# A change to a kernel

A Trainium2 kernel in Tile. Each change is traced through the code before it is run; then its result is given, and at the end why.

## The inputs

From the reference program:

~~~python
D_MODEL = 1024
BATCH = 1
SEQ = 512
DEPTH = 1
HEAD_DIM = 64
FOX_HEADS = 8
FOX_WIDTH = FOX_HEADS * HEAD_DIM
DIFF_HEADS = 4
DIFF_QK_WIDTH = DIFF_HEADS * 2 * HEAD_DIM
DIFF_V_DIM = 2 * HEAD_DIM
DIFF_V_WIDTH = DIFF_HEADS * DIFF_V_DIM
IN_WIDTH = 3 * FOX_WIDTH + FOX_HEADS + 2 * DIFF_QK_WIDTH + DIFF_V_WIDTH + 2 * D_MODEL
MEM_LEN = 256
CROSS_HEADS = 4
CROSS_WIDTH = CROSS_HEADS * HEAD_DIM
N_GROUPS = 4
EXPERTS_PER_GROUP = 8
N_EXPERTS = N_GROUPS * EXPERTS_PER_GROUP
TOP_K = 2
D_FF_EXPERT = 512
MOE_BLOCK = 256
Q_BLOCK = 128
ROPE_THETA = 10000.0
NORM_EPS = 1e-6
SUBLN_EPS = 1e-5
FGATE_BIAS_INIT = 3.0
kernel_name = 'hybrid_fox_diffattn_hmoe_block'
~~~

The reference program's inputs, by name, type and shape:

~~~text
x: float32 [1, 512, 1024]
mem: float32 [1, 256, 1024]
positions: int32 [1, 512]
g_mix: float32 [1, 1024]
w_in: float32 [1, 1024, 5128]
b_fgate: float32 [1, 8]
w_branch_a: float32 [1, 512, 1024]
w_branch_b: float32 [1, 512, 1024]
w_out: float32 [1, 1024, 1024]
lambda_q1: float32 [1, 64]
lambda_k1: float32 [1, 64]
lambda_q2: float32 [1, 64]
lambda_k2: float32 [1, 64]
g_diff_sub: float32 [1, 128]
g_cross: float32 [1, 1024]
g_mem: float32 [1, 1024]
w_cq: float32 [1, 1024, 256]
w_ckv: float32 [1, 1024, 512]
w_co: float32 [1, 256, 1024]
g_ffn: float32 [1, 1024]
w_group: float32 [1, 1024, 4]
b_group: float32 [1, 4]
w_expert: float32 [1, 1024, 32]
b_expert: float32 [1, 32]
w_exp_gate: float32 [1, 32, 1024, 512]
w_exp_up: float32 [1, 32, 1024, 512]
w_exp_down: float32 [1, 32, 512, 1024]
g_final: float32 [1024]
~~~

## The kernel

This version passes the check below. Parts that the changes do not touch are left out, as marked.

~~~python
import math
from contextlib import ExitStack
from fractions import Fraction
import concourse.bass as bass
import concourse.tile as tile
from concourse import mybir
from concourse.bass import ds
from concourse._compat import with_exitstack
F32 = mybir.dt.float32
F32R = mybir.dt.float32r
BF = mybir.dt.bfloat16
I32 = mybir.dt.int32
AF = mybir.ActivationFunctionType
OP = mybir.AluOpType
AX = mybir.AxisListType
P = 128
D = 1024
S = 512
NT = S // P
KD = D // P
MEM = 256
NE = 32
CAP = 64
QUAD = 4
NEG = -1.0e30
NPG = 18
NLD = 3
NPG2 = 4
RING = 15
EARLY = {10: "Z", 11: "Y"}
FF = 512
LAM0 = 0.8 - 0.6 * math.exp(-0.0)
@with_exitstack
def tile_hybrid_block(
    ctx: ExitStack,
    tc: tile.TileContext,
    x, mem, w_branch_a, w_branch_b, w_out, g_mem, w_cq, w_ckv, w_co, x_t, w_inp, small_a, small_b, small_c, w_gu, w_dn, out,
):
    nc = tc.nc
    V, A, PE, G = nc.vector, nc.scalar, nc.tensor, nc.gpsimd
    cp = ctx.enter_context(tc.tile_pool(name="cp", bufs=1))
    pgp = ctx.enter_context(tc.tile_pool(name="pgp", bufs=NPG))
    ps = ctx.enter_context(tc.tile_pool(name="ps", bufs=1, space=bass.MemoryType.PSUM))
    ctx.enter_context(tc.manual_schedule())
    wstack, cstack = ExitStack(), ExitStack()
    c2 = cstack.enter_context(tc.tile_pool(name="c2", bufs=1, side="right"))
    c1 = wstack.enter_context(tc.tile_pool(name="c1", bufs=1))
    wk = wstack.enter_context(tc.tile_pool(name="wk", bufs=2))
    def page(shape, dt, name):
        return pgp.tile(list(shape), dt, name=name, tag="pg")
    bufs = {"w": 7, "pt": 5, "xn": 3, "tiny": 32, "ld": NLD}
    def work(shape, dt, name, tag="w"):
        return wk.tile(list(shape), dt, name=name, tag=tag, bufs=bufs[tag])
    def half(shape, dt, name):
        return work(shape, dt, name, "pt")
    def big(name, shape=(P, D), dt=F32, tag="xn"):
        return work(shape, dt, name, tag)
    def tiny(shape, name, dt=F32):
        return work(shape, dt, name, "tiny")
    def bank(name, tag):
        return ps.tile([P, 512], F32, name=name, tag=tag, bufs={"a": 2, "s": 4, "y": 2}[tag])
    def bcast(ap, n):
        return bass.AP(tensor=ap.tensor, offset=ap.offset, ap=[[0, P], [1, n]])
    xv = x[0].rearrange("(t p) d -> p t d", p=P)
    X = [page([P, 2, D], F32, f"x{i}") for i in range(2)]
    def xt(t):
        return X[t // 2][:, t % 2]
    def gvec(src, name, tag="xn"):
        t = big(name, tag=tag)
        nc.sync.dma_start(t, bcast(src, D))
        return t
    sma = c1.tile([P, 409], F32, name="sma")
    nc.scalar.dma_start(sma, small_a)
    gm, gcc, bf, invf, gsub = (sma[:, a:b] for a, b in ((0, 8), (8, 16), (16, 24), (24, 56), (376, 377)))
    lamv = sma[:, 56:312].rearrange("p (i c) -> p i c", c=64)
    lg_r = sma[:, 312:376].rearrange("p (k c) -> p k c", c=8)
    pos_i = sma[:, 377:381].bitcast(I32)
    A.preload_act_table_set("natural_log_exp_and_others")
    XT = []
    def xt_load(t):
        XT.append(big(f"xT{t}", (P, KD, P)))
        nc.sync.dma_start(XT[t].rearrange("p k s -> p (k s)"), x_t[t])
    xt_load(0)
    class Stream:
        def __init__(self):
            self.spec, self.raw, self.hl = [], {}, {}
            self.loaded = self.done = self.next = 0
            self.lazy = False
            self.pool = set(range(12, 64)) - {57, 59}
            self.scale, self.new, self.land, self.ahead = {}, {}, {}, {}
        def add(self, src, k, n):
            self.spec.append((src, k, n))
            return len(self.spec) - 1
        def load(self, upto):
            while self.loaded < min(upto, 2 * len(self.spec), self.done + self.ahead.get(self.loaded // 2, NLD)):
                i, j = divmod(self.loaded, 2)
                src, k, n = self.spec[i]
                sl = slice(j * k // 2, (j + 1) * k // 2)
                if i in self.land:
                    if j == 0:
                        self.land[i] = page([P, k, n], F32, f"wr{i}")
                    raw = self.land[i][:, sl]
                else:
                    raw = work([P, k // 2, n], F32, f"wr{i}{j}", "ld")
                self.raw[self.loaded] = raw
                nc.sync.dma_start(raw, src[:, sl])
                if i in self.scale:
                    G.tensor_tensor(raw, raw, self.scale[i][:, sl, None].to_broadcast([P, k // 2, n]), op=OP.mult)
                self.loaded += 1
        def split(self, upto):
            while self.done < min(upto, 2 * len(self.spec)):
                i, j = divmod(self.done, 2)
                self.load(self.done + 1)
                _, k, n = self.spec[i]
                if j == 0:
                    self.hl[i] = [self.new.get((i, u), page)([P, k, n], F32R, f"w{u}{i}") for u in "hl"]
                hi, lo = self.hl[i]
                sl = slice(j * k // 2, (j + 1) * k // 2)
                split(hi[:, sl], lo[:, sl], self.raw[self.done], G if self.done in self.pool else V)
                self.done += 1
                self.load(self.done + 4)
        def use(self, i, j=0):
            self.split(2 * i + 1 + j)
            self.next = 2 * i + 3 + j
            if not self.lazy:
                self.more()
            return self.hl[i]
        def more(self):
            self.split(self.next)
    def split(hi, lo, src, E=V):
        A.activation(hi, src, AF.Copy)
        E.tensor_tensor(lo, src, hi.bitcast(F32), op=OP.subtract)
    W = Stream()
    def wcols(col):
        return W.add(w_inp[(col - 8 * (col > 1536)) // 256].rearrange("p (k n) -> p k n", k=KD), KD, 256)
    c_fv = [0, 0]
    c_fq, c_fk, c_dq, c_dk, c_dv = [0, 0], [0, 0], [0, 0], [0, 0], [0, 0]
    c_fv[0] = wcols(1024)
    c_fq[0] = wcols(0)
    c_fk[0] = wcols(512)
    c_fv[1] = wcols(1280)
    c_fq[1] = wcols(256)
    c_fk[1] = wcols(768)
    c_dq[0] = wcols(1544)
    c_dk[0] = wcols(2056)
    c_dv[0] = wcols(2568)
    c_dq[1] = wcols(1800)
    c_dk[1] = wcols(2312)
    c_dv[1] = wcols(2824)
    W.load(2)
    xt_load(1)
    nc.sync.dma_start(X[0], xv[:, 0:2])
    xt_load(2)
    W.load(3)
    jp = c1.tile([P, P], F32, name="jp")
    G.iota(jp, pattern=[[1, P]], base=0, channel_multiplier=-1, allow_small_or_imprecise_dtypes=True)
    identf = cp.tile([P, P], F32, name="identf")
    V.tensor_scalar(identf, jp, 0.0, None, op0=OP.is_equal)
    epsd = cp.tile([P, 1], F32, name="epsd")
    G.memset(epsd, 1e-6)
    onesf = c1.tile([P, P], F32, name="onesf")
    G.memset(onesf, 1.0)
    onesb = c2.tile([P, P], BF, name="onesb")
    G.memset(onesb, 1.0)
    smc = cp.tile([P, 2 * KD], F32, name="smc")
    gfc, gfn = smc[:, 0:KD], smc[:, KD:2 * KD]
    smb = c2.tile([P, KD * 36 + 36], F32, name="smb")
    wr = smb[:, 0:KD * 36].rearrange("p (k c) -> p k c", c=36)
    br = smb[:, KD * 36:]
    rT = c1.tile([P, NT], F32, name="rT")
    RT = c1.tile([P, S], F32, name="RT")
# ... lines 172 to 186 left out
    def newton(yf, v, name, y2=None):
        t = tiny([P, 1], f"{name}_t")
        V.scalar_tensor_tensor(t, yf, v, yf, op0=OP.mult, op1=OP.mult)
        V.tensor_scalar(t, t, -0.5, 1.5, op0=OP.mult, op1=OP.add)
        y2 = tiny([P, 1], f"{name}_z") if y2 is None else y2
        V.tensor_tensor(y2, yf, t, op=OP.mult)
        return y2
# ... lines 194 to 212 left out
    def t4(dst, src, n=4):
        for j in range(n):
            PE.transpose(dst[:, j * P:(j + 1) * P], src[:, j * P:(j + 1) * P], identf)
    def mm3(o, lh, ll, rh, rl, first, last):
        PE.matmul(o, lh, rh, start=first, stop=False)
        PE.matmul(o, lh, rl, start=False, stop=False)
        PE.matmul(o, ll, rh, start=False, stop=last)
    def gemm(o, nk, lh, ll, rh, rl):
        for k in range(nk):
            mm3(o, lh(k), ll(k), rh(k), rl(k), k == 0, k == nk - 1)
    HH = [page([P, 4, S], F32R, f"hh{q}") for q in range(2)]
    HL = [page([P, 4, S], F32R, f"hl{q}") for q in range(2)]
    def hk(H, k, sl=slice(0, S)):
        return H[k // 4][:, k % 4, sl]
    fv = page([P, NT, 512], F32, "fv")
    def nat_unit(chunk, t, dst, d0, name, nt=1, tag="a"):
        wh, wl = W.use(chunk, t // 2)
        o = bank(f"{name}p{t}", tag)
        for i in range(nt):
            sl = slice((t + i) * P, (t + i + 1) * P)
            gemm(o[:, 256 * i:256 * i + 256], KD, lambda k: hk(HH, k, sl), lambda k: hk(HL, k, sl),
                 lambda k: wh[:, k, :], lambda k: wl[:, k, :])
        def evac():
            for i in range(nt):
                A.activation(dst[:, t + i, d0:d0 + 256], o[:, 256 * i:256 * i + 256], AF.Copy, scale=rT[:, t + i:t + i + 1])
        return evac
    def t_unit(chunk, j, evac, name):
        wh, wl = W.use(chunk, j)
        o = bank(f"{name}p{j}", "a")
        sl = slice(j * P, (j + 1) * P)
        gemm(o, KD, lambda k: wh[:, k, sl], lambda k: wl[:, k, sl], lambda k: hk(HH, k), lambda k: hk(HL, k))
        return lambda: evac(j, o)
    def h_split(t, qs=(0, 1)):
        sl = slice(t * P, (t + 1) * P)
        for q in qs:
            split(HH[q][:, :, sl], HL[q][:, :, sl], XT[t][:, 4 * q:4 * q + 4])
    def h_gain(t, E, k0=0, n=KD):
        v = XT[t][:, k0:k0 + n]
        E.tensor_tensor(v, v, gm[:, k0:k0 + n, None].to_broadcast([P, n, P]), op=OP.mult)
    def h_stat(t):
        rms_stat(xt(t), f"nx{t}", out=rT[:, t:t + 1])
# ... lines 254 to 256 left out
    W.lazy = True
# ... lines 258 to 264 left out
    for t in range(NT):
        evs.append(nat_unit(c_fv[0], t, fv, 0, "fv0", tag="as"[t // 2]))
        if t + 1 < NT:
            h_split(t + 1)
# ... lines 269 to 283 left out
    W.lazy = False
    lg = c1.tile([P, KD, 16], F32R, name="lg")
# ... lines 286 to 299 left out
    def fox_unit(c, w, j):
        if c not in fqk:
            fqk[c] = [page([P, 2, 2, S], F32R, f"fqk{c}{u}") for u in "hl"]
        h, l = (t[:, w, j] for t in fqk[c])
        sc = 0.125 if w == 0 else 1.0
        def evac(j, o):
            v = work([P, S], F32, f"fn{w}{c}{j}")
            V.tensor_tensor(v, o, RT, op=OP.mult)
            A.activation(h, v, AF.Copy, scale=sc)
            V.scalar_tensor_tensor(l, v, sc, h.bitcast(F32), op0=OP.mult, op1=OP.subtract)
        return t_unit((c_fq, c_fk)[w][c], j, evac, f"f{'qk'[w]}{c}")
# ... lines 311 to 328 left out
    trif = c1.tile([P, P], F32, name="trif")
    V.tensor_scalar(trif, jp, 0.0, None, op0=OP.is_ge)
    identb = c1.tile([P, P], BF, name="identb")
    V.tensor_scalar(identb, jp, 0.0, None, op0=OP.is_equal)
    maskb = c1.tile([P, P], BF, name="maskb")
    V.tensor_scalar(maskb, jp, 0.0, NEG, op0=OP.is_gt, op1=OP.mult)
    ltb = c2.tile([P, P], BF, name="ltb")
    V.tensor_scalar(ltb, jp, 0.0, None, op0=OP.is_ge)
    cT = big("cT", (64, S), F32R)
    jm = c1.tile([64, 8], F32, name="jm")
    G.iota(jm, pattern=[[-1, 8]], base=0, channel_multiplier=1, allow_small_or_imprecise_dtypes=True)
    jm2 = c1.tile([64, 8], F32, name="jm2")
    V.tensor_scalar(jm2, jm, 0.0, -1.0, op0=OP.is_equal, op1=OP.mult)
    V.tensor_scalar(jm, jm, 32.0, -1.0, op0=OP.is_equal, op1=OP.mult)
    sel8 = c1.tile([64, 8], F32R, name="sel8")
# ... lines 344 to 351 left out
    cq = c1.tile([P, NT, 8], F32, name="cq")
# ... lines 353 to 361 left out
    def cut(v, nbits):
        m, e = math.frexp(v)
        s = 2.0 ** (nbits - e)
        return math.floor(v * s) / s
    rot = {}
    def scratch(i):
        return rot["sc"][:, i].rearrange("p (t f) -> p t f", f=32)
    def rotary_angles():
# ... lines 370 to 377 left out
        MAGIC = 1.5 * 2.0 ** 23
# ... lines 379 to 400 left out
        def horner(coefs, r):
            G.tensor_scalar(r, z2, coefs[-1], coefs[-2], op0=OP.mult, op1=OP.add)
            for c in reversed(coefs[:-2]):
                G.tensor_tensor(r, r, z2, op=OP.mult)
                G.tensor_scalar(r, r, c, None, op0=OP.add)
            return r
# ... lines 407 to 419 left out
    def rotary_spread():
        r = big("rot", (P, 2, S))
        for i, nm in enumerate("cs"):
            pt = bank("pt4" + nm, "s")
            t4(pt, rot["d4" + nm].rearrange("p t a b -> p (t a b)"))
            V.tensor_tensor(r[:, i], pt, RT, op=OP.mult)
        rot["cos"], rot["sin"] = r[:, 0], r[:, 1]
    lam = c1.tile([P, 1], F32, name="lam")
    gs8 = c1.tile([P, 1], F32, name="gs8")
    def lam_calc():
        V.tensor_scalar(gs8, gsub, 1.0 - LAM0, None, op0=OP.mult)
        es = []
        for i in range(2):
            lj = work([P, 64], F32, f"lj{i}")
            l = tiny([P, 1], f"l{i}")
            V.tensor_tensor_reduce(lj, lamv[:, 2 * i], lamv[:, 2 * i + 1], 1.0, 0.0, OP.mult, OP.add, l)
            e = tiny([P, 1], f"e{i}")
            A.activation(e, l, AF.Exp)
            es.append(e)
        V.scalar_tensor_tensor(lam, es[0], LAM0, es[1], op0=OP.add, op1=OP.subtract)
    YAH = page([P, 4, S], F32R, "yah")
    YAL = page([P, 4, S], F32R, "yal")
    def qk_mm(banks, rows, d, j, q0, n):
        for u, w in ((0, 0), (0, 1), (1, 0)):
            for o, r0 in zip(banks, rows):
                r = slice(r0, r0 + 64)
                PE.matmul(o[:, 0:n], d[u][r, 0, j, q0:q0 + P], d[w][r, 1, j, 0:n], start=(u + w == 0), stop=False)
    class Fox:
        state = {}
        def __init__(self, pr, b):
            self.pr, self.b, self.n = pr, b, (b + 1) * P
        def prep(self):
            st = Fox.state[self.pr] = {"cb": big(f"cb{self.pr}", (P, 2, S))}
            for i in range(2):
                o = bank(f"cbp{self.pr}{i}", "s")
                h = 2 * self.pr + i
                PE.matmul(o, sel8[:, h:h + 1].to_broadcast([64, P]), cT, start=True, stop=True)
                A.activation(st["cb"][:, i, :], o, AF.Copy)
        def scores(self):
            pr, b, n = self.pr, self.b, self.n
            d = fqk[pr // 2]
            self.banks = [bank(f"sf{pr}{b}{i}", "s") for i in range(2)]
            qk_mm(self.banks, [0, 64], d, pr % 2, b * P, n)
            for i in range(2):
                PE.matmul(self.banks[i][:, b * P:n], identb, maskb, start=False, stop=True)
# ... lines 465 to 481 left out
        def combine(self):
            ri = tiny([P, 2], f"ri{self.pr}{self.b}")
            V.reciprocal(ri, self.ls)
            for i in range(2):
                p = self.p[i][:, 0:self.n]
                V.tensor_scalar(p, p, ri[:, i:i + 1], None, op0=OP.mult)
        def trans(self):
            self.tb = [bank(f"tf{self.pr}{self.b}{i}", "s") for i in range(2)]
            for i in range(2):
                t4(self.tb[i], self.p[i], self.b + 1)
        def copy(self):
            self.pt = []
            for i in range(2):
                r = half([P, S], F32, f"pf{self.pr}{self.b}{i}")
                (V.tensor_copy if i == 0 else A.copy)(r[:, 0:self.n], self.tb[i][:, 0:self.n])
                self.pt.append(r)
        def av(self):
            pr, b = self.pr, self.b
# ... lines 500 to 512 left out
    swp = c1.tile([P, P], F32R, name="swp")
    def swap_matrix():
        for i in range(4):
            sl = slice(32 * i, 32 * i + 32)
            sg = 1.0 if i % 2 else -1.0
            V.tensor_scalar(swp[:, sl], jp[:, sl], 32.0 * sg, sg, op0=OP.is_equal, op1=OP.mult)
    def rope_unit(g, w, j):
# ... lines 520 to 523 left out
        def evac(j, o):
# ... lines 525 to 527 left out
            def rest():
                sw = bank(nm + "s", "a")
                PE.matmul(sw, swp, h, start=True, stop=False)
                PE.matmul(sw, swp, l, start=False, stop=True)
                b1 = work([P, S], F32, nm + "b")
                V.tensor_tensor(b1, sw, rot["sin"], op=OP.mult)
                V.tensor_tensor(a1, a1, b1, op=OP.add)
                split(h, l, a1)
            late.append(rest)
        return t_unit((c_dq, c_dk)[w][g], j, evac, f"d{'qk'[w]}{g}")
    YB = {}
    class Diff:
        state = {}
        def __init__(self, g, b):
            self.g, self.b, self.n = g, b, (b + 1) * P
        def scores(self):
            g, b, n = self.g, self.b, self.n
            d = dqk[g]
            self.banks = [bank(f"sd{g}{b}{i}", "s") for i in range(4)]
            for j in range(2):
                qk_mm(self.banks[2 * j:2 * j + 2], [0, 64], d, j, b * P, n)
            for i in range(4):
                PE.matmul(self.banks[i][:, b * P:n], identb, maskb, start=False, stop=True)
        def soft(self):
            g, b, n = self.g, self.b, self.n
            mx = tiny([P, 4], f"dx{g}{b}")
            bi = tiny([P, 4], f"db{g}{b}")
            ls = tiny([P, 4], f"dl{g}{b}")
            p = []
            for i in range(4):
                V.tensor_reduce(mx[:, i:i + 1], self.banks[i][:, 0:n], axis=AX.X, op=OP.max)
                V.tensor_scalar(bi[:, i:i + 1], mx[:, i:i + 1], -0.125, None, op0=OP.mult)
                t = work([P, S], F32, f"T{g}{b}{i}")
                A.activation(t[:, 0:n], self.banks[i][:, 0:n], AF.Exp, bias=bi[:, i:i + 1], scale=0.125,
                             accum_out=ls[:, i:i + 1])
                p.append(t)
            self.p, self.ls = p, ls
        def combine(self):
            g, b, n = self.g, self.b, self.n
            ri = tiny([P, 4], f"dr{g}{b}")
            V.reciprocal(ri, self.ls)
            rl = tiny([P, 4], f"dm{g}{b}")
            V.tensor_scalar(rl, ri, lam, None, op0=OP.mult)
            for u in range(2):
                p1, p2 = self.p[2 * u], self.p[2 * u + 1]
                V.tensor_scalar(p2[:, 0:n], p2[:, 0:n], rl[:, 2 * u + 1:2 * u + 2], None, op0=OP.mult)
                V.scalar_tensor_tensor(p1[:, 0:n], p1[:, 0:n], ri[:, 2 * u:2 * u + 1], p2[:, 0:n],
                                       op0=OP.mult, op1=OP.subtract)
        def trans(self):
            self.tb = [bank(f"td{self.g}{self.b}{i}", "s") for i in range(2)]
            for i in range(2):
                t4(self.tb[i], self.p[2 * i], self.b + 1)
        def copy(self):
            self.pt = []
            for i in range(2):
                r = half([P, S], F32, f"pd{self.g}{self.b}{i}")
                (V.tensor_copy if i == 0 else A.copy)(r[:, 0:self.n], self.tb[i][:, 0:self.n])
                self.pt.append(r)
        def av(self):
            g, b = self.g, self.b
            if b % 2 == 0:
                Diff.state["y"] = bank(f"zo{g}{b}", "y").rearrange("p (t h d) -> p t h d", t=2, h=2)
            yo = Diff.state["y"]
            for u in range(2):
                h = 2 * g + u
                for j in range(b + 1):
                    PE.matmul(yo[:, b % 2, u], self.pt[u][:, j * P:(j + 1) * P], dv[:, j, h * P:(h + 1) * P],
                              start=(b % 2 == 0 and u == 0 and j == 0), stop=(j == b), skip_group_check=True)
            if b % 2 == 1:
                s4 = tiny([P, 2, 2], f"s4{g}{b}")
                sj = work([P, 2, 2, P], F32, f"sj{g}{b}")
                for u in range(2):
                    for hh in range(2):
                        A.activation(sj[:, u, hh], yo[:, u, hh], AF.Square, accum_out=s4[:, u, hh:hh + 1])
                self.r4 = rsqrt(s4.rearrange("p a b -> p (a b)"), 4, 1.0 / P, 1e-5, f"rq{g}{b}")
                self.yo = yo
                return self.finish
        def scale(self):
            yn = work([P, 4, P], F32, f"zn{self.g}{self.b}")
            V.tensor_tensor(yn, self.yo.rearrange("p t h d -> p (t h) d"),
                            self.r4[:, :, None].to_broadcast([P, 4, P]), op=OP.mult)
            self.yn = yn
        def finish(self):
            g, b = self.g, self.b
            pt = bank(f"tz{g}{b}", "a")
            for u in range(2):
                for hh in range(2):
                    PE.transpose(pt[:, (2 * hh + u) * P:(2 * hh + u + 1) * P], self.yn[:, 2 * u + hh, :], identf)
            ptv = pt.rearrange("p (h q) -> p h q", h=2)
            def evac():
                yh = YB["h"][:, 2 * g:2 * g + 2, (b - 1) * P:(b + 1) * P]
                yl = YB["l"][:, 2 * g:2 * g + 2, (b - 1) * P:(b + 1) * P]
                A.activation(yh, ptv, AF.Copy, scale=gs8)
                V.scalar_tensor_tensor(yl, ptv, gs8, yh.bitcast(F32), op0=OP.mult, op1=OP.subtract)
            return evac
    ckv = w_ckv[0].rearrange("(k p) n -> p k n", p=P)
    M = {}
    def mem_load():
        M["x"] = page([P, 2, D], F32, "mt")
        nc.sync.dma_start(M["x"], mem[0].rearrange("(t p) d -> p t d", p=P))
        M["g"] = gvec(g_mem, "gb_mem")
    def mem_stat():
        ss = tiny([P, 2], "nm_ss")
        for t in range(2):
            junk = work([P, D], BF, f"nm{t}_j")
            A.activation(junk, M["x"][:, t], AF.Square, accum_out=ss[:, t:t + 1])
        M["r"] = rsqrt(ss, 2, 1.0 / D, 1e-6, "nm")
    def mem_norm(t):
        M["xn", t] = xn = big(f"nm{t}_n")
        V.scalar_tensor_tensor(xn, M["x"][:, t], M["r"][:, t:t + 1], M["g"], op0=OP.mult, op1=OP.mult)
    def mem_trans(t):
        if t == 0:
            M["h"] = page([P, KD, MEM], F32R, "mth")
            M["l"] = page([P, KD, MEM], F32R, "mtl")
        sl = slice(t * P, (t + 1) * P)
        for q in range(2):
            pt = bank(f"tm{t}{q}", "s")
            t4(pt, M["xn", t][:, q * 512:(q + 1) * 512])
            split(M["h"][:, 4 * q:4 * q + 4, sl], M["l"][:, 4 * q:4 * q + 4, sl],
                  pt.rearrange("p (a b) -> p a b", b=P))
        return None
    c_kv = {}
    def kv_unit(i, j):
        if "k" not in M:
            M["k"] = page([P, 4, MEM], F32R, "kch")
            M["v"] = c2.tile([P, 2, MEM], F32, name="cv")
        wh, wl = W.use(c_kv[i], j)
        o = bank(f"kv{i}{j}", "a")[:, 0:256]
        sl = slice(j * P, (j + 1) * P)
        if i == 0:
            gemm(o, KD, lambda k: wh[:, k, sl], lambda k: wl[:, k, sl], lambda k: M["h"][:, k, :],
                 lambda k: M["l"][:, k, :])
        else:
            gemm(o, KD, lambda k: M["h"][:, k, sl], lambda k: M["l"][:, k, sl], lambda k: wh[:, k, :],
                 lambda k: wl[:, k, :])
        if i == 0:
            return lambda: split(M["k"][:, j], M["k"][:, 2 + j], o)
        return lambda: A.activation(M["v"][:, j], o, AF.Copy)
    wbr = [w[0].rearrange("(k p) n -> p k n", p=P) for w in (w_branch_a, w_branch_b)]
    c_ga, c_wa, c_gb, c_wb = [], [], [], []
    for c in range(4):
        c_ga.append(wcols(3080 + 256 * c))
        if c % 2 == 1:
            c_wa.append(W.add(wbr[0][:, :, 256 * (c - 1):256 * (c + 1)], 4, 512))
    for c in range(4):
        c_gb.append(wcols(4104 + 256 * c))
        if c == 3:
            for i in range(2):
                c_kv[i] = W.add(ckv[:, :, 256 * i:256 * i + 256], KD, 256)
        if c % 2 == 1:
            c_wb.append(W.add(wbr[1][:, :, 256 * (c - 1):256 * (c + 1)], 4, 512))
    GT = {}
    def gate_unit(br_, c, j):
        key = (br_, c // 2)
        if key not in GT:
            GT[key] = page([P, 4, S], F32, f"g{br_}{c // 2}")
        d = GT[key][:, 2 * (c % 2) + j]
        def evac(j, o):
            V.tensor_tensor(d, o, RT, op=OP.mult)
            A.activation(d, d, AF.Tanh, scale=0.5)
        return t_unit((c_ga, c_gb)[br_][c], j, evac, f"w{br_}{c}")
    MH, ML = {}, {}
    def branch_unit(br_, c, j):
        wh, wl = W.use((c_wa, c_wb)[br_][c], j // 2)
        YH, YL = (YAH, YAL) if br_ == 0 else (YB["h"], YB["l"])
        o = bank(f"br{br_}{c}{j}", "a")
        sl = slice(j * P, (j + 1) * P)
        gemm(o, 4, lambda k: wh[:, k, sl], lambda k: wl[:, k, sl], lambda k: YH[:, k, :], lambda k: YL[:, k, :])
        def evac():
            ga = GT[br_, c][:, j]
            V.scalar_tensor_tensor(ga, ga, 1.0, o, op0=OP.add, op1=OP.mult)
            if br_ == 0:
                return
            if not MH:
                for i in range(2):
                    MH[i] = page([P, KD, S // 2], F32R, f"mh{i}")
                    ML[i] = page([P, KD, S // 2], F32R, f"ml{i}")
            V.tensor_tensor(ga, ga, GT[0, c][:, j], op=OP.add)
            for i in range(2):
                sl = slice(i * S // 2, (i + 1) * S // 2)
                A.activation(MH[i][:, 4 * c + j], ga[:, sl], AF.Copy, scale=0.5)
                V.scalar_tensor_tensor(ML[i][:, 4 * c + j], ga[:, sl], 0.5, MH[i][:, 4 * c + j].bitcast(F32),
                                       op0=OP.mult, op1=OP.subtract)
        return evac
    units = []
    dv = None
    def u_fv1():
        for t in range(0, NT, 2):
            units.append(lambda t=t: nat_unit(c_fv[1], t, fv, 256, "fv1", 2))
    def u_dv(c):
        for t in range(0, NT, 2):
            units.append(lambda t=t: nat_unit(c_dv[c], t, dv, 256 * c, f"dv{c}", 2))
    u_fv1()
    for w in range(2):
        for j in range(2):
            units.append(lambda w=w, j=j: fox_unit(1, w, j))
    for w in range(2):
        for j in range(2):
            units.append(lambda w=w, j=j: rope_unit(0, w, j))
    u_dv(0)
    for w in range(2):
        for j in range(2):
            units.append(lambda w=w, j=j: rope_unit(1, w, j))
    u_dv(1)
    for br_ in range(2):
        for c in range(4):
            for j in range(2):
                if (br_, c) == (1, 3):
                    units.append(lambda j=j: mem_trans(j))
                units.append(lambda br_=br_, c=c, j=j: gate_unit(br_, c, j))
            if (br_, c) == (0, 3):
                units.append(lambda: mem_load())
            if (br_, c) == (1, 0):
                units.append(lambda: mem_stat())
            if (br_, c) in ((1, 1), (1, 2)):
                units.append(lambda c=c: mem_norm(c - 1))
            if (br_, c) == (1, 3):
                for i in range(2):
                    for j in range(2):
                        units.append(lambda i=i, j=j: kv_unit(i, j))
            if c % 2 == 1:
                for j in range(4):
                    units.append(lambda br_=br_, c=c, j=j: branch_unit(br_, c // 2, j))
    wov = w_out[0].rearrange("(k p) n -> p k n", p=P)
    c_wo = [W.add(wov[:, :, 256 * c:256 * c + 256], KD, 256) for c in range(4)]
    c_cq = W.add(w_cq[0].rearrange("(k p) n -> p k n", p=P), KD, 256)
    W.scale[c_cq] = gcc
    c_co = W.add(w_co[0].rearrange("(k p) n -> p k n", p=P), 2, D)
    W.ahead = {c_wo[2]: 4, c_wo[3]: 3, c_cq: 2, c_co: 2}
    W.land = dict.fromkeys(W.ahead)
    units.reverse()
    its = [Fox(pr, b) for pr in range(4) for b in range(NT)] + [Diff(g, b) for g in range(2) for b in range(NT)]
    def unit():
        ev = None
        while ev is None:
            ev = units.pop()()
        return ev
    prev = fin = done = rows = None
    W.lazy = True
    Fox(0, 0).prep()
    for n, it in enumerate(its):
        it.scores()
        it.soft()
        while late:
            late.pop(0)()
        fe = rows() if rows is not None else None
        ev = unit()
        if fe is not None:
            fe()
        fin2 = prev.av() if prev is not None else None
        if n == 1:
            swap_matrix()
        if n == 2:
            rotary_angles()
        if n == 3:
            rotary_tables()
        if n == 4:
            lam_calc()
        if n == 5:
            rotary_spread()
        if n == 7:
            dv = page([P, NT, 512], F32, "dv")
        it.combine()
        if fin is not None and isinstance(done, Diff):
            done.scale()
        W.more()
        if isinstance(it, Diff):
            ev()
            while late:
                late.pop(0)()
            ev = unit()
            W.more()
        it.trans()
        if isinstance(it, Diff):
            it.copy()
            ev()
        else:
            ev()
            it.copy()
        rows = fin
        if isinstance(it, Fox) and it.b == NT - 1 and it.pr < 3:
            Fox(it.pr + 1, 0).prep()
        if n == 15:
            YB["h"] = page([P, 4, S], F32R, "ybh")
            YB["l"] = page([P, 4, S], F32R, "ybl")
        done, prev, fin = prev, it, fin2
    W.lazy = False
    fe = rows()
    ev = unit()
    fe()
    fin2 = prev.av()
    ev()
    ev = unit()
    ev()
    ev = unit()
    prev.scale()
    fe = fin2()
    ev()
    fe()
    while units:
        unit()()
        if len(units) == 4:
            X = [page([P, 2, D], F32, f"xr{i}") for i in range(2)]
            for i in range(2):
                nc.sync.dma_start(X[i], xv[:, 2 * i:2 * i + 2])
        if len(units) < 4:
            W.split(2 * c_wo[1] + 2 - len(units))
    A.preload_act_table_set("natural_log_exp_and_others")
    wstack.close()
    pg2 = ctx.enter_context(tc.tile_pool(name="pg2", reuse_waits="tile", bufs=NPG2))
    gq = ctx.enter_context(tc.tile_pool(name="gq", reuse_waits="tile", bufs=1))
    wk = wstack.enter_context(tc.tile_pool(name="wk2", reuse_waits="tile", bufs=2))
    bufs = {"w": 1, "tiny": 32, "q": 2, "qt": 1, "y": 1, "hT": 2, "R": NT}
    def page2(shape, dt, name):
        return pg2.tile(list(shape), dt, name=name, tag="pg2")
    W.new[c_co, "h"] = page2
    def out_unit(t, c, *more):
        wh, wl = W.hl[c_wo[c]]
        o = {}
        for u in (t, *more):
            o[u] = bank(f"wop{c}{u}", "a")[:, 0:256]
            for k in range(KD - 1 if more else KD):
                out_part(o[u], u, wh, wl, k)
        for u in (t, *more):
            if more:
                out_part(o[u], u, wh, wl, KD - 1)
            xs = xt(u)[:, 256 * c:256 * c + 256]
            V.tensor_tensor(xs, o[u], xs, op=OP.add)
    def out_part(o, t, wh, wl, k):
        sl = slice(t % 2 * P, (t % 2 + 1) * P)
        mm3(o, MH[t // 2][:, k, sl], ML[t // 2][:, k, sl], wh[:, k, :], wl[:, k, :], k == 0, k == KD - 1)
    CX = {}
    def x_stat(t, name, pool=False):
        CX[name, t] = rms_stat(xt(t), f"{name}{t}", pool)
    def cross_trans(t):
        CX["h", t] = c = page2([P, 2, KD, P], F32R, f"chl{t}")
        pts = [bank(f"tc{t}{q}", "s") for q in range(2)]
        for q in range(2):
            t4(pts[q], xt(t)[:, q * 512:(q + 1) * 512])
        for q in range(2):
            split(c[:, 0, 4 * q:4 * q + 4], c[:, 1, 4 * q:4 * q + 4], pts[q].rearrange("p (a b) -> p a b", b=P))
    def cross_q(t):
        c = CX["h", t]
        wh, wl = W.hl[c_cq]
        o = bank(f"cq{t}", "a")[:, 0:256]
        gemm(o, KD, lambda k: c[:, 0, k], lambda k: c[:, 1, k], lambda k: wh[:, k, :], lambda k: wl[:, k, :])
        CX["q", t] = q = work([P, 256], F32, f"cqn{t}", "q")
        A.activation(q, o, AF.Copy, scale=CX["nc", t])
    def cross_qt(t):
        pt = bank(f"cqt{t}", "s")
        t4(pt, CX["q", t], 2)
        CX["qt", t] = q = work([P, 2, 2, P], F32R, f"cqT{t}", "qt")
        split(q[:, 0], q[:, 1], pt[:, 0:256].rearrange("p (a b) -> p a b", b=P))
    def cross_scores(t):
        CX["s", t] = banks = [bank(f"cs{t}{i}", "s") for i in range(2)]
        q, k = CX["qt", t], M["k"]
        for m in range(2):
            for u, w in ((0, 0), (0, 1), (1, 0)):
                for i in range(2):
                    r = slice(64 * i, 64 * i + 64)
                    PE.matmul(banks[i][:, m * MEM:(m + 1) * MEM], q[r, u, m], k[r, 2 * w + m], start=(m + u + w == 0),
                              stop=(u == 1), skip_group_check=True)
    def cross_soft(t):
        mx = tiny([P, 4], f"cmx{t}")
        CX["l", t] = ls = tiny([P, 4], f"cls{t}")
        CX["pp", t] = pp = page2([P, 2, 2, S], F32, f"cp{t}")
        CX["p", t] = p = [pp[:, 0, i].rearrange("p (m k) -> p m k", m=2) for i in range(2)]
        for i in range(2):
            b = CX["s", t][i]
            V.tensor_reduce(mx[:, 2 * i:2 * i + 2], b.rearrange("p (m k) -> p m k", m=2), axis=AX.X, op=OP.max,
                            negate=True)
            for m in range(2):
                A.activation(p[i][:, m, :], b[:, m * MEM:(m + 1) * MEM], AF.Exp, bias=mx[:, 2 * i + m:2 * i + m + 1],
                             accum_out=ls[:, 2 * i + m:2 * i + m + 1])
    def cross_scale(t):
        ri = tiny([P, 4], f"cri{t}")
        V.reciprocal(ri, CX["l", t])
        for i in range(2):
            p = CX["p", t][i]
            for m in range(2):
                V.tensor_scalar(p[:, m], p[:, m], ri[:, 2 * i + m:2 * i + m + 1], None, op0=OP.mult)
    def cross_ptrans(t):
        CX["pt", t] = r = []
        for i in range(2):
            b = bank(f"cpt{t}{i}", "s")
            t4(b, CX["p", t][i].rearrange("p m k -> p (m k)"))
            w = CX["pp", t][:, 1, i]
            (V.tensor_copy if i == 0 else A.copy)(w, b)
            r.append(w)
    def cross_av(t):
        yo = bank(f"cy{t}", "y")
        for m in range(2):
            for j in range(2):
                for i in range(2):
                    h = 2 * m + i
                    PE.matmul(yo[64 * i:64 * i + 64, m * P:m * P + P], M["v"][:, j, h * 64:h * 64 + 64],
                              CX["pt", t][i][:, (2 * m + j) * P:(2 * m + j + 1) * P], start=(m + j == 0), stop=(j == 1),
                              skip_group_check=True)
        CX["yT", t] = y = work([P, 2, 2, P], F32R, f"cyT{t}", "y")
        split(y[:, 0], y[:, 1], yo[:, 0:256].rearrange("p (a b) -> p a b", b=P))
    def cross_out(t):
        wh, wl = W.hl[c_co]
        y = CX["yT", t]
        for c in range(2):
            o = bank(f"co{t}{c}", "a")
            sl = slice(512 * c, 512 * c + 512)
            gemm(o, 2, lambda k: y[:, 0, k], lambda k: y[:, 1, k], lambda k: wh[:, k, sl], lambda k: wl[:, k, sl])
            xs = xt(t)[:, sl]
            V.tensor_tensor(xs, o, xs, op=OP.add)
    L = cp.tile([P, NT, 36], F32, name="L")
    def ffn_split(t):
        if t % 2 == 0:
            for u in "hl":
                CX[u, t // 2] = page([P, 2, D], F32R, f"hn{u}{t // 2}")
        h, l = CX["h", t // 2][:, t % 2], CX["l", t // 2][:, t % 2]
        r = CX["nf", t]
        A.activation(h, xt(t), AF.Copy, scale=r)
        V.scalar_tensor_tensor(l, xt(t), r, h.bitcast(F32), op0=OP.mult, op1=OP.subtract)
    def ffn_stat(t):
        x_stat(t, "nf", True)
    def x_trans(t):
        CX["hT", t] = hT = work([P, KD, P], F32, f"hT{t}", "hT")
        for q in range(2):
            pt = bank(f"tr{t}{q}", "s")
            t4(pt, xt(t)[:, q * 512:(q + 1) * 512])
            (V.tensor_copy if q == 0 else A.copy)(hT[:, 4 * q:4 * q + 4].rearrange("p a b -> p (a b)"), pt)
    def router(t):
        hT = CX["hT", t]
        o = bank(f"lg{t}", "y")
        for k in range(KD):
            PE.matmul(o[0:36, 0:P], wr[:, k], hT[:, k], start=(k == 0), stop=(k == KD - 1))
        lT = work([36, P], F32, f"lT{t}", "q")
        V.tensor_copy(lT, o[0:36, 0:P])
        CX["lT", t] = lT
    def router_t(t):
        o = bank(f"lgt{t}", "y")
        PE.transpose(o[:, 0:36], CX["lT", t], identf[0:36, 0:36])
        V.scalar_tensor_tensor(L[:, t], o[:, 0:36], CX["nf", t], br, op0=OP.mult, op1=OP.add)
    def iota(shape, pattern, base, mult, name, pool=cp):
        t = pool.tile(shape, F32, name=name)
        G.iota(t, pattern=pattern, base=base, channel_multiplier=mult, allow_small_or_imprecise_dtypes=True)
        return t
# ... lines 970 to 973 left out
    ge64 = c2.tile([P, 1], F32, name="ge64")
    G.tensor_scalar(ge64, slot_p, 64.5, -64.0, op0=OP.is_gt, op1=OP.mult)
    G.tensor_tensor(slot_p, slot_p, ge64, op=OP.add)
    identr = cp.tile([NE, NE], BF, name="identr")
    G.tensor_copy(identr, identf[0:NE, 0:NE])
    Mb = c2.tile([P, NT, NE], BF, name="Mb")
    Wh = [cp.tile([P, NT, NE], F32, name=f"Wh{i}") for i in range(2)]
    mm_ = cp.tile([P, NT, 3], F32, name="mm_")
    def route(t):
        R = work([P, 4, NE + 4], F32, f"R{t}", "R")
# ... lines 984 to 987 left out
        def g8(v):
            return v.rearrange("p (g e) -> p g e", g=4)
        def masked(out, v, pen, m):
            return lambda: V.tensor_tensor_reduce(g8(out), g8(v), pen, 1.0, -3.4e38, OP.add, OP.max, m)
        def ranked(out, v, m, down):
            return lambda: V.scalar_tensor_tensor(out, v, m, down, op0=OP.is_equal, op1=OP.mult)
        def top(k, v):
            return lambda: V.tensor_reduce(k, v, axis=AX.X, op=OP.max)
        def compare(out, v, k, op, by=None):
            return lambda: V.tensor_scalar(out, v, k, by, op0=op, **({} if by is None else {"op1": OP.mult}))
# ... lines 998 to 1014 left out
    def route_step(t):
        if t not in routes:
            routes[t] = route(t)
        routes[t].pop(0)()
    rk = cp.tile([P, NT, NE], F32, name="rk")
    GQ, XG = {}, {}
    def ranks(t):
        if t == 0:
            CX["pr"] = bank("pr", "y")
        for u in range(t + 1):
            PE.matmul(CX["pr"][:, t * NE:(t + 1) * NE], ltb if u == t else onesb, Mb[:, u], start=(t == 0),
                      stop=(u == t), skip_group_check=True)
        V.tensor_tensor(rk[:, t], CX["pr"][:, t * NE:(t + 1) * NE], Mb[:, t], op=OP.mult)
    def onehot(q, t):
        if t == 0:
            GQ[q] = gq.tile([P, NT, QUAD, CAP], F32R, name="G", tag="G")
        V.tensor_tensor(GQ[q][:, t], rk[:, t, QUAD * q:QUAD * q + QUAD, None].to_broadcast([P, QUAD, CAP]),
                        slot_f[:, None, :].to_broadcast([P, QUAD, CAP]), op=OP.is_equal)
    def gather(q, kb, t, o, first):
        for u in "hl":
            PE.matmul(o, CX[u, t // 2][:, t % 2, kb * P:(kb + 1) * P], GQ[q][:, t].rearrange("p e s -> p (e s)"),
                      start=(first and u == "h"), stop=(t == NT - 1 and u == "l"), skip_group_check=True)
    def gather0(t, i):
        if t == 0 and i == 0:
            CX["g0"] = [bank(f"ga{i}", "s") for i in range(4)]
        o = CX["g0"][i].rearrange("p (j s) -> p j s", j=2)
        for j in range(2):
            gather(0, 2 * i + j, t, o[:, j], t + j == 0)
    class Experts:
        def __init__(self):
            self.pages, self.pool, self.next = {}, {}, 0
            self.early = {}
        def fetch(self, new, e, i):
            if i < 4:
                t, w = new([P, 2, 2, FF], F32, f"gu{i}"), w_gu
            else:
                t, w, i = new([P, 2, 2, FF], F32, f"dn{i}"), w_dn, i - 4
            src = w[e, i] if isinstance(e, int) else w[ds(e, 1), i].rearrange("o p n -> (o p) n")
            nc.sync.dma_start(t.rearrange("p a b f -> p (a b f)"), src)
            return t
        def load(self, new):
            while self.next in EARLY:
                self.next += 1
            if self.next < 6 * NE:
                self.pool[self.next] = new
                self.one(self.next, new)
                self.next += 1
# ... lines 1062 to 1077 left out
        def used(self, *ns):
            for n in ns:
                if n != max(EARLY):
                    self.load(self.pool[n])
    EX = Experts()
# ... lines 1083 to 1120 left out
    whl = cp.tile([P, NT, NE, 2], F32R, name="whl")
    cnti = cp.tile([1, NE + 1], I32, name="cnti")
    wstack.close()
    cstack.close()
    mk = ctx.enter_context(tc.tile_pool(name="mk", reuse_waits="tile", bufs=2))
    def mt(shape, name, dt=F32, bufs=2):
        return mk.tile(list(shape), dt, name=name, tag=name, bufs=bufs)
# ... lines 1128 to 1150 left out
    WS = {}
    mA = mt([P, 5, 256], "A", F32, 1)
    def gather_out(q, kb, o):
        if kb == 0:
            XG[q] = XG[q - 1] if q else page([P, KD, QUAD * CAP], F32, "xg")
        A.activation(XG[q][:, kb], o, AF.Copy, scale=gfc[:, kb:kb + 1])
    def gather_all(q, kb):
        o = bank(f"ga{kb}", "s")[:, 0:QUAD * CAP]
        for t in range(NT):
            gather(q, kb, t, o, t == 0)
        gather_out(q, kb, o)
    def slot_weights(q):
        o = bank("ws", "s")
        for i in range(2):
            for t in range(NT):
                PE.matmul(o[:, 4 * i:4 * i + 4], GQ[q][:, t, 2 * i:2 * i + 2].rearrange("p e s -> p (e s)"),
                          whl[:, t, QUAD * q + 2 * i:QUAD * q + 2 * i + 2].rearrange("p e u -> p (e u)"),
                          start=(i + t == 0), stop=(t == NT - 1), skip_group_check=True)
        w = mt([P, 2], "ws")
        for a in range(2):
            r = slice(CAP * a, CAP * a + CAP)
            V.tensor_reduce(w[r], o[r, 0:8].rearrange("p (i a u) -> p i a u", a=2, u=2)[:, :, a], axis=AX.X, op=OP.add)
        WS[2 * q], WS[2 * q + 1] = w[:, 0:1], w[:, 1:2]
    def gate_up(gu, xg, w, i):
        for j in range(2):
            for f in range(2):
                PE.matmul(gu[64 * f:64 * f + 64, :], xg(2 * i + j), w[:, :, j, 256 * f:256 * f + 256],
                          start=(i + j == 0), stop=(i + j == 4))
    def silu_mul(gu, th, h):
        A.activation(th, gu[:, 0:256], AF.Tanh, scale=0.5)
        V.scalar_tensor_tensor(th, th, 1.0, gu[:, 0:256], op0=OP.add, op1=OP.mult)
        V.tensor_tensor(h, th, gu[:, 256:512], op=OP.mult)
        return h
    def hidden_t(h, hT):
        pt = bank("pth", "s")
        t4(pt, h, 2)
        A.activation(hT.rearrange("p a b s -> p (a b s)"), pt[:, 0:256], AF.Copy, scale=0.5)
        return hT
    def slot4(t):
        return t.rearrange("p (a b s) -> p a b s", a=2, b=2)
    def down(hT, w, f, y, js=(0, 1)):
        for j in js:
            for a in range(len(hT)):
                PE.matmul(y[j][64 * a:64 * a + 64, :], hT[a][:, f % 2, f // 2], w(a, f)[:, j, f % 2],
                          start=(f == 0), stop=(f == 3))
    def down_out(y, ws, rows, y2=None, js=(0, 1)):
        y2 = y2 or mt([P, 2, 2, FF], "Y", F32R, 1)
        yh, yl = y2[:, 0], y2[:, 1]
        for j in js:
            A.activation(yh[rows, j], y[j][rows], AF.Copy, scale=ws)
            V.scalar_tensor_tensor(yl[rows, j], y[j][rows], ws, yh[rows, j].bitcast(F32), op0=OP.mult, op1=OP.subtract)
        return yh[rows], yl[rows]
    at = xt
    def combine(y, oh, t):
        banks = [bank(f"cb{j}", "s") for j in range(2)]
        for u in range(2):
            for j in range(2):
                PE.matmul(banks[j], oh[:, t * P:(t + 1) * P], y[u][:, j], start=(u == 0), stop=(u == 1))
        for j in range(2):
            sl = slice(512 * j, 512 * j + 512)
            xs = at(t)[:, sl]
            V.tensor_tensor(xs, banks[j], xs, op=OP.add)
    rkT = mA[0:NE, 3].bitcast(BF)
    def slots_t(p):
        o = bank("oh", "s")
        for a in range(2):
            PE.matmul(o[64 * a:64 * a + 64, :], identr[:, 2 * p + a:2 * p + a + 1].to_broadcast([NE, CAP]), rkT,
                      start=True, stop=True)
        oh = mt([P, S], "ohT", F32R, 1)
        V.tensor_scalar(oh, o, slot_p, None, op0=OP.is_equal)
        return oh
    def ranks_t():
        prt = bank("prt", "y")
        for t in range(NT):
            PE.transpose(prt[0:NE, t * P:(t + 1) * P], rk[:, t], identf)
        A.activation(rkT, prt[0:NE, :], AF.Copy)
# ... lines 1227 to 1275 left out
    def x_bank(t):
        xb[t] = b = bank(f"xb{t}", "assy"[t])
        PE.matmul(b, identf, at(t)[:, 512:], start=True, stop=False)
    def first_rows(i):
        if i == 0:
            gather0(NT - 1, 0)
        if i == 1:
            ranks_t()
        if i < 3:
            gather0(NT - 1, i + 1)
        for i in [0, 1] if i == 0 else [i + 1] if i < 3 else []:
            for j in range(2):
                gather_out(0, 2 * i + j, CX["g0"][i][:, 256 * j:256 * j + 256])
    gfin = []
    def gain_rows():
        dg = page([P, KD, P], F32, "dg")
        ones = mA[:, 4, 0:P]
        G.memset(ones, 1.0)
        V.tensor_tensor(dg, identf[:, None, :].to_broadcast([P, KD, P]), gfn[:, :, None].to_broadcast([P, KD, P]),
                        op=OP.mult)
        gfin.append(gq.tile([P, D], F32, name="gfin", tag="G"))
        for j in range(2):
            o = bank(f"gf{j}", "s")
            PE.matmul(o, ones, dg[:, 4 * j:4 * j + 4].rearrange("p a b -> p (a b)"), start=True, stop=True)
            A.activation(gfin[0][:, 512 * j:512 * j + 512], o, AF.Copy)
    prev = None
    for p in range(NE // 2):
# ... lines 1303 to 1306 left out
        for a in range(2):
# ... lines 1308 to 1317 left out
            if e == 0:
                weights()
            h.append(silu_mul(gu, mA[:, 4 * a], mA[:, 4 * a]))
            if a == 0 and more and qi == 0 and p > 0:
                for t in range(NT):
# ... lines 1323 to 1333 left out
        for t in range(NT):
# ... lines 1335 to 1341 left out
            if t == 1:
                hT.append(hidden_t(h[1], slot4(mA[:, 2])))
        if late:
            slot_weights(q + 1)
# ... lines 1346 to 1359 left out
    def down_half(j, fs=range(4)):
        for f in fs:
            down(hT, lambda a, f: EX.pages[2 * p + a, 4 + f // 2], f, y, (j,))
    def rows(o, t, j, first):
        for u in range(2):
            PE.matmul(o, oh[:, t * P:(t + 1) * P], y2[:, u, j], start=first and u == 0, stop=(u == 1))
    def half_sum(t):
        b = bank(f"cl{t}", "sass"[t])
        rows(b, t, 0, True)
        xs = at(t)[:, 0:512]
        V.tensor_tensor(xs, b, xs, op=OP.add)
    def half_stat(t):
        xs = at(t)[:, 0:512]
        if t < NT // 2:
            A.activation(junk, xs, AF.Square, accum_out=st[:, t, 0:1])
        else:
            V.tensor_tensor_reduce(junk2, xs, xs, 1.0, 0.0, OP.mult, OP.add, st[:, t, 0:1])
        G.tensor_scalar(st[:, t, 2:3], st[:, t, 0:1], 1.0 / D, 1e-6, op0=OP.mult, op1=OP.add)
    def half_gain(t):
        xs = at(t)[:, 0:512]
        G.tensor_tensor(xs, xs, gfin[0][:, 0:512], op=OP.mult)
    def last(t):
        if t == NT - 1:
            x_bank(t)
        rows(xb[t], t, 1, False)
        s1, q, ln, r0 = (st[:, t, i:i + 1] for i in range(1, 5))
        A.activation(junk, xb[t], AF.Square, accum_out=s1)
        A.activation(ln, s1, AF.Ln, scale=1.0 / D, bias=q)
        A.activation(r0, ln, AF.Exp, scale=-0.5)
    def factor(t):
        s1, q, _, r0, v, w, r = (st[:, t, i:i + 1] for i in range(1, 8))
        E = V if t in (0, NT - 1) else G
        E.tensor_scalar(v, s1, 1.0 / D, q, op0=OP.mult, op1=OP.add)
        E.tensor_tensor(w, r0, v, op=OP.mult)
        E.tensor_tensor(w, w, r0, op=OP.mult)
        E.tensor_scalar(w, w, -0.5, 1.5, op0=OP.mult, op1=OP.add)
        E.tensor_tensor(r, r0, w, op=OP.mult)
    def norm(t):
        r = st[:, t, 7:8]
        xo = page([P, D], F32, "xo")
        if t == 0:
            V.tensor_scalar(xo[:, 0:512], at(t)[:, 0:512], r, None, op0=OP.mult)
        else:
            A.activation(xo[:, 0:512], at(t)[:, 0:512], AF.Copy, scale=r)
        V.scalar_tensor_tensor(xo[:, 512:], xb[t], r, gfin[0][:, 512:], op0=OP.mult, op1=OP.mult)
        for sl in (slice(0, 512), slice(512, D)) if t in (0, NT - 1) else (slice(0, D),):
            nc.sync.dma_start(ov[:, t, sl], xo[:, sl])
# ... lines 1407 to 1433 left out
_INV_FREQ = (
# ... lines 1435 to 1443 left out
_INS = ['x', 'mem', 'w_branch_a', 'w_branch_b', 'w_out', 'g_mem', 'w_cq', 'w_ckv', 'w_co', 'x_t', 'w_inp', 'small_a', 'small_b', 'small_c',
        'w_gu', 'w_dn']
_OUTS = [((1, 512, 1024), 'float32')]
def kernel(**inputs):
# ... lines 1448 to 1459 left out
    def cols(v):
        return v.reshape(-1, P).T
    def rows(v):
        return _np.broadcast_to(v.reshape(1, -1), (P, v.size))
    def tiles(v):
        return v.reshape(KD, P, -1).transpose(1, 0, 2).reshape(P, -1)
# ... lines 1466 to 1478 left out
    for name in _INS:
        a = _np.ascontiguousarray(given[name])
        arrays[f"in_{name}_dram"] = a
        args.append(nc.dram_tensor(f"in_{name}_dram", a.shape, _mybir.dt.from_np(a.dtype), kind="ExternalInput").ap())
    for i, (shape, dtype) in enumerate(_OUTS):
        dt = _mybir.dt.from_np(_np.dtype(dtype))
        args.append(nc.dram_tensor(f"out_{i}_dram", shape, dt, kind="ExternalOutput").ap())
# ... lines 1486 to 1491 left out
~~~

## The check

Each version is built for the chip and then run in the instruction-level simulator with its race detector on. The run must end, and the outputs must be finite and agree with the reference within bounds. A version can fail by a data race, a semaphore race, a deadlock, NaN or inf, wrong values, a read of memory that it has not written, or a refusal by the build. The simulator fills memory that was never written with NaN and refuses most reads of bytes that still belong to an earlier tile. Tile gives a tile its slot at its first write; tiles of one tag take their slots in the order in which the code first writes them, while other ready work may be reordered; a deadlock over slots is found when the kernel is built.

## Change 1, to the kernel above

~~~diff
--- before.py
+++ after.py
@@ -23,7 +23,7 @@
 CAP = 64
 QUAD = 4
 NEG = -1.0e30
-NPG = 18
+NPG = 19
 NLD = 3
 NPG2 = 4
 RING = 15
@@ -667,15 +667,15 @@
     c_ga, c_wa, c_gb, c_wb = [], [], [], []
     for c in range(4):
         c_ga.append(wcols(3080 + 256 * c))
-        if c % 2 == 1:
-            c_wa.append(W.add(wbr[0][:, :, 256 * (c - 1):256 * (c + 1)], 4, 512))
+    for c in range(2):
+        c_wa.append(W.add(wbr[0][:, :, 512 * c:512 * c + 512], 4, 512))
     for c in range(4):
         c_gb.append(wcols(4104 + 256 * c))
         if c == 3:
             for i in range(2):
                 c_kv[i] = W.add(ckv[:, :, 256 * i:256 * i + 256], KD, 256)
-        if c % 2 == 1:
-            c_wb.append(W.add(wbr[1][:, :, 256 * (c - 1):256 * (c + 1)], 4, 512))
+    for c in range(2):
+        c_wb.append(W.add(wbr[1][:, :, 512 * c:512 * c + 512], 4, 512))
     GT = {}
     def gate_unit(br_, c, j):
         key = (br_, c // 2)
@@ -745,9 +745,9 @@
                 for i in range(2):
                     for j in range(2):
                         units.append(lambda i=i, j=j: kv_unit(i, j))
-            if c % 2 == 1:
+            for c2_ in ((), (0, 1))[c == 3]:
                 for j in range(4):
-                    units.append(lambda br_=br_, c=c, j=j: branch_unit(br_, c // 2, j))
+                    units.append(lambda br_=br_, c=c2_, j=j: branch_unit(br_, c, j))
     wov = w_out[0].rearrange("(k p) n -> p k n", p=P)
     c_wo = [W.add(wov[:, :, 256 * c:256 * c + 256], KD, 256) for c in range(4)]
     c_cq = W.add(w_cq[0].rearrange("(k p) n -> p k n", p=P), KD, 256)
@@ -791,7 +791,7 @@
         if fin is not None and isinstance(done, Diff):
             done.scale()
         W.more()
-        if isinstance(it, Diff):
+        for _ in range(isinstance(it, Diff) + (it.b == NT - 1)):
             ev()
             while late:
                 late.pop(0)()
~~~

### Trace

1. The diff, in order.
   - `NPG` goes from 18 to 19. It is the slot count of tag "pg" in `pgp`, so SBUF grows by one page.
   - The stream order becomes ga0..ga3, wa0, wa1, gb0..gb3, kv0, kv1, wb0, wb1. The wa/wb column slices are rewritten.
   - The unit order changes. The eight `branch_unit` calls of each branch now follow gate c == 3.
   - The extra-unit `if` becomes a `for` whose count is `isinstance(it, Diff) + (it.b == NT - 1)`. It touches banks "a", pages "pg", tags "w" and "ld", and `late`.

2. Slices. The old slice, `256 * (c - 1):256 * (c + 1)` with c = 1, 3, gave 0:512 and 512:1024. The new `512 * c:512 * c + 512` with c = 0, 1 gives the same two, and the shape [P, 4, 512] is unchanged. Closed.

3. Does the stream order match the order of use? `split` advances `done` strictly, so a unit that needs a chunk placed behind one that is still unused splits both, and the unused one holds its pages until it is used.
   - Branch 0 units: gates c = 0..3, `mem_load`, then `branch_unit(0, 0, j)` and `branch_unit(0, 1, j)`, matching ga0..3, wa0, wa1.
   - Branch 1 units: gates 0..2, mem_trans with gate 3, four kv units, eight branch units, matching gb0..3, kv0, kv1, wb0, wb1.
   - `range(4)` calls `W.use(c_wa[c], j // 2)`. `lambda br_=br_, c=c2_, j=j` binds every value at creation. `c2_` does not shadow the pool `c2`.
   - The orders agree.

4. Unit numbers per trip. u0-1 are fv1, u2-5 fox 1, u6-9 rope 0, u10-11 dv0, u12-15 rope 1, u16-17 dv1, and from u18 the gates. A Fox trip takes one unit, or two at b = 3.
   - n=0 u0; n=3 u3,u4; n=4 u5; n=5 u6; n=7 u8,u9; n=8 u10; n=11 u13,u14; n=14 u17; n=15 u18,u19.
   - A Diff trip takes two units, or three at n = 19 and n = 23.

5. Does rope unit u6, now at n = 5 instead of 6, read `rot` too early? `unit()` only emits the gemm; `ev()` runs after `it.trans()`. `if n == 5: rotary_spread()` stands between them and sets `rot["cos"]` and `rot["sin"]`. `rest`, with `V.tensor_tensor(b1, sw, rot["sin"], op=OP.mult)`, runs at n = 6. `swp` is written at n = 1. Part of `rope_unit` is left out, and the printed order is sufficient for the rest.

6. Is `dv` still None for u10? `if n == 7: dv = page(...)` precedes u10 at n = 8, and the lambda reads the name when called. `fqk[1]` is complete at n = 4 and first used at n = 8. `dqk` (u6-9, u12-15) and dv1 (u17) are complete before Diff starts at n = 16.

7. Do branch 0 units read `YAH`/`YAL` before the last Fox block has written them? Fox(3,3) is n = 15. Its `av` runs at n = 16, its result becomes `fin` at the end of 16 and `rows` at the end of 17, and `rows()` and `fe()` run at n = 18. Units: n=16 u20,21; n=17 u22,23; n=18 u24,25; n=19 `mem_load` then branch (0,0,0..2). The first read is at n = 19, after the write.

8. Tail. n=20 and n=21 take the next four branch units, n=22 takes the last branch-0 unit and gate (1,0,0), and n=23 takes gate (1,0,1), then `mem_stat` with gate (1,1,0), then (1,1,1). The three later `unit()` calls take `mem_norm(0)` with gate (1,2,0), gate (1,2,1), and `mem_norm(1)`, `mem_trans(0)` with gate (1,3,0). Branch 1 units come in `while units`, after the final `fe()` has written `YB`. The last four are still `branch_unit(1, 1, 0..3)`, so `len(units) == 4` triggers at the same place. `GT[0, c]` is finished before `GT[1, c]` adds it.

9. PSUM "a" has two banks. An extra turn does `ev()`, which empties its bank, drains `late` (one bank `sw`), and then takes the next unit. Banks rotate in program order. Nothing circular is seen.

10. Page slots: is 19 enough? At the end of n = 15 these are live: hh/hl 4, fv 1, fqk1 2, YA 2, dqk 4, dv 1, GT(0,0) 1, which is 15. The ga0 pair and the ga1 pair make 19, since `self.next = 2 * i + 3 + j` pulls in the next chunk. `ybh`/`ybl` take slots only at first write, by Diff's evac. The ga2 pair comes at n = 16, after ga0's last use. So 19 suffices and 18 would not. The deadlock question closes, and it explains the raised constant.

11. Does a nineteenth page fit? A page is 2·1024·4 = 8192 bytes per partition.
    - pgp: 19·8192 = 155648.
    - wk: w 7·2048 = 14336; pt 5·2048 = 10240; xn 3·4096 = 12288; ld 3·4096 = 12288; tiny 32·16 = 512 at least. Sum 49664.
    - c1, printed tiles: sma 1636, jp 512, onesf 512, rT 16, RT 2048, lg 512, trif 512, identb 256, maskb 256, jm/jm2/sel8 96, cq 128, swp 512, lam/gs8 8. Sum 7004.
    - c2: onesb 256, smb 1296, ltb 256, cv 2048, ge64 4, Mb 256. Sum 4116.
    - cp: identf 512, epsd 4, smc 64, L 576, identr 64, Wh 1024, mm_ 48, rk 512, whl 1024, cnti 132, slot tables about 260. Sum about 4220.
    - Total about 220650.

12. The Trainium skill's SBUF page gives 224 KiB active per partition and about 208 KiB (212992) usable once the descriptor scratch is taken. With 18 pages the sum is about 212460, just under. With 32-byte rounding of the small tiles it would edge some 200 bytes over, so rounding is finer or some tile is smaller than assumed; left-out lines also hide tiles. With 19 pages the excess is about 7.5 KiB, more than that uncertainty.

13. The second phase is a cross-check: 19·8192 = 155648; pg2 4·8192 = 32768; gq 4096; wk2 about 19 KiB (hT 8192, qt 2048, y 2048, q 2048, R 2304, w about 2048, tiny 512); c2 and cp about 8300. That is about 220000, and with 18 pages about 211800. Two separate phases ending within about 1.2 KiB of 212992 at 18 pages suggests a kernel sized to that limit. The lines that create the builder object are in `kernel` and left out, so a smaller scratch reservation cannot be excluded.

14. Weighing. The reordering, the extra units, the data dependences and the slot count all close. What remains is space: the added page exceeds the usable partition in two phases, which would be met at build before anything runs. If the reservation is smaller than assumed, the change should pass. The riskiest access would then be the ga1 pages at n = 15, which take the nineteenth slot. The forecast is a build refusal for lack of SBUF space.

Verdict before the run: the build refuses it (chance of passing: 42 in 100).

### Result

The version passed the check. It also gave the right result on a Trainium2 chip.

## Why change 1 passed

A near version read memory that it had not written, or went out of bounds:

~~~text
RuntimeError: Attempt to read data for sbuf tensor ybh_2219 (id: 323) accessed memory that's potentially conflicting with
  - wl15_2425 (line 50, id: 351)
~~~

From that version to this one:

~~~diff
--- before.py
+++ after.py
@@ -675,6 +675,6 @@
             for i in range(2):
                 c_kv[i] = W.add(ckv[:, :, 256 * i:256 * i + 256], KD, 256)
-        if c % 2 == 1:
-            c_wb.append(W.add(wbr[1][:, :, 256 * (c - 1):256 * (c + 1)], 4, 512))
+    for c in range(2):
+        c_wb.append(W.add(wbr[1][:, :, 512 * c:512 * c + 512], 4, 512))
     GT = {}
     def gate_unit(br_, c, j):
@@ -746,5 +746,5 @@
                     for j in range(2):
                         units.append(lambda i=i, j=j: kv_unit(i, j))
-            for c2_ in ((), (0, 1))[c == 3] if br_ == 0 else ((), (c // 2,))[c % 2]:
+            for c2_ in ((), (0, 1))[c == 3]:
                 for j in range(4):
                     units.append(lambda br_=br_, c=c2_, j=j: branch_unit(br_, c, j))
~~~

The place most likely to break was a branch-1 `branch_unit` reading `YB["h"]` before the last Diff block has filled it. The gemm reads all 512 columns of all four rows of `YB`. The final `fe()` writes Diff(1,3)'s part.

Here the three units taken after the loop and before that `fe()` are gates: (1,2,0), (1,2,1) and (1,3,0). `for c2_ in ((), (0, 1))[c == 3]:` puts every branch-1 `branch_unit` behind gate (1,3,1) and the kv units, so they are emitted in `while units`, after `fe()`.

The near version's `((), (c // 2,))[c % 2]` put `branch_unit(1, 0, j)` after gate (1,1,1), which is the last unit of trip 23, with only `mem_norm(0)` between. The three later calls then took `branch_unit(1, 0, 0)` to `branch_unit(1, 0, 2)`. The first of these stands even before the `fe()` of Diff(1,1).

The message fits. `ybh` takes its slot at trip 20, and `wl15` is the low page of ga3, last used at trip 18, so the unfilled parts of `ybh` still belong to it. The rule, that such bytes may not be read, is the checker's and is stated under "The check".

The trace in hindsight. Step 12 went wrong, and step 13 leaned on it. It took "about 208 KiB (212992) usable" as the build's limit. The tiles of step 11 do add to about 220650 bytes with 19 pages, and the build accepted them, so that figure from the Trainium skill is not this kernel's limit; 224 KiB is 229376 bytes.

Two signs were on the page. The skill describes the 16 KiB as the ring carveout of DMAs issued from GpSimd, and every printed `dma_start` is on `nc.sync` or `nc.scalar`. Step 12 also found its own sum just under the limit at 18 pages, and slightly over it with 32-byte rounding, in a kernel that passes, and explained that away.

Step 10's "18 would not" is unproved: a missing slot may only delay the first write of a page (not run). Its count of 19 also keeps the fqk1 pair, whose last printed reads, in the `scores` of trip 15, come before the `W.more()` that makes the ga1 pair; without that pair the list gives 17.

Step 8 did close the real risk, in one clause, but step 14 then named the ga1 pages as the riskiest access.

To carry over. When units are reordered in a software pipeline, list which unit each late call takes and check that every part of a tile that it reads has been written by then. If a space sum already puts a passing kernel at or over the assumed limit, doubt the limit.
